# A change to a kernel

A Trainium2 kernel in raw Bass. Each change is traced through the code before it is run; then its result is given, and at the end why.

## The inputs

From the reference program:

~~~python
D_MODEL = 1024
BATCH = 1
SEQ = 512
DEPTH = 1
HEAD_DIM = 64
A_HEADS = 6
A_BRANCHES = ((128, 1), (512, 4), (2048, 16))
B_HEADS = 4
B_KEY_DIM = 32
B_VAL_DIM = 64
B_GATE_RANK = 16
B_GATE_TAU = 16.0
B_CHUNK = 16
C_HEADS = 6
C_BLOCK = 256
C_TOPK = 3
C_QCHUNK = 16
REL_BUCKETS = 32
REL_MAX_DIST = 2048
D_FF = 4 * D_MODEL
EPS = 1e-6
NEG_INF = -1e30
A_WIDTH = A_HEADS * HEAD_DIM
B_QK = B_HEADS * B_KEY_DIM
B_WIDTH = B_HEADS * B_VAL_DIM
C_WIDTH = C_HEADS * HEAD_DIM
MIX_WIDTH = A_WIDTH + B_WIDTH + C_WIDTH
IN_SIZES = (A_WIDTH, A_WIDTH, A_WIDTH, B_QK, B_QK, B_WIDTH, B_WIDTH, B_GATE_RANK, C_WIDTH, C_WIDTH, C_WIDTH)
IN_WIDTH = sum(IN_SIZES)
D_RNN = 1280
RNN_BLOCK = 64
N_RNN_BLOCKS = D_RNN // RNN_BLOCK
CONV_WIDTH = 4
LRU_C = 8.0
N_HEADS_MLA = 16
QK_NOPE = 64
QK_ROPE = 32
V_HEAD = 64
Q_LORA = 384
KV_LORA = 256
ROPE_THETA = 10000.0
Q_BLOCK = 128
D_FF_2 = 2816
FFN_CONV = 3
D_IN = D_RNN + Q_LORA + KV_LORA + QK_ROPE + 2 * D_MODEL
def setup_inputs(seed=0):
    out = dict(first_inputs(seed))
    for name, value in second_inputs(seed + 1).items():
        if name != "x":
            out[name + "_2"] = value
    return out
def setup_inputs(seed=0):
    import zlib
    import numpy as np
    out = dict(_drawn_inputs(seed))
    spreads = {}
    factors = {'norm1_w': 3.622,
     'gla_b_a': 4.137,
     'gla_norm_w': 8.0,
     'norm2_w': 3.366,
     'final_norm_w': 2.829,
     'b_ada_2': 3.409,
     'norm1_g_2': 8.0,
     'conv_b_2': 7.486,
     'b_gate_a_2': 64.0,
     'b_gate_x_2': 64.0,
     'q_norm_g_2': 8.0,
     'w_uq_2': 3.319,
     'kv_norm_g_2': 8.0,
     'norm2_g_2': 8.0,
     'ffn_conv_b_2': 33.593,
     'final_g_2': 7.708}
    for name, (base, spread) in spreads.items():
        noise = np.random.default_rng([zlib.crc32(name.encode()), seed]).standard_normal(out[name].shape)
        drawn = base * np.exp(spread * noise) if base else spread * noise
        out[name] = __import__('jax').numpy.asarray(drawn.astype(out[name].dtype))
    for name, factor in factors.items():
        out[name] = (out[name] * factor).astype(out[name].dtype)
    return out
~~~

## The kernel

This version passes the check below. Parts that the changes do not touch are left out, as marked.

~~~python
import math
from contextlib import ExitStack
import numpy as np
import concourse.bass as bass
from concourse import mybir
F32 = mybir.dt.float32
F32R = mybir.dt.float32r
I32 = mybir.dt.int32
ACT = mybir.ActivationFunctionType
ALU = mybir.AluOpType
AX_X = mybir.AxisListType.X
ds = bass.ds
P = 128
SEQ = 512
D_MODEL = 1024
KT = D_MODEL // P
# ... lines 17 to 20 left out
HEAD_DIM = 64
# ... lines 22 to 24 left out
REL_BUCKETS, REL_MAX_DIST = 32, 2048
# ... lines 26 to 30 left out
NB_B = 7
PAIRS = (A_HEADS + C_HEADS) // 2
TAB = SEQ + P
# ... lines 34 to 48 left out
N_MLA, NOPE, ROPE, VH, Q_LORA, KV_LORA = 16, 64, 32, 64, 384, 256
# ... lines 50 to 55 left out
LAG = 4
DOWN_KS = (8, 7, 7)
RNN_KS = (5, 5)
VEC_GROUPS = [
# ... lines 60 to 68 left out
VEC_ROWS = []
_at = 0
for _g in VEC_GROUPS:
    VEC_ROWS.append((_at, sum(n for _, n in _g)))
# ... lines 73 to 75 left out
N_VEC = _at
C_IDENT, C_STRIP = 0, P
# ... lines 78 to 83 left out
def shape_constants():
# ... lines 85 to 92 left out
    onehot = (bucket[None, :] == np.arange(REL_BUCKETS)[:, None]).astype(f32)
# ... lines 94 to 106 left out
    half = ROPE // 2
# ... lines 108 to 122 left out
class Steps:
    def __init__(self, eng, sem):
        self.eng, self.sem, self.before, self.k, self.at, self.inside = eng, sem, 0, 0, 0, False
# ... lines 126 to 128 left out
        self.k, self.at, self.per, self.inside = 0, per * i, per, True
    def leave(self, rounds):
        assert self.k == self.per, (self.k, self.per)
        self.before, self.k, self.at, self.inside = self.before + self.per * rounds, 0, 0, False
    def done(self, ins):
        self.k += 1
        ins.then_inc(self.sem, 1)
        self.eng.wait_ge(self.sem, self.at + (self.before + self.k))
# ... lines 137 to 141 left out
        self.n0, self.b0, self.nb, self.ks = Phase.slots, Phase.blocks, nb, ks
        Phase.slots += nb * len(ks)
        Phase.blocks += nb * counted
    def slot(self, n):
        return (self.n0 + n) % 2
    def bank(self, b):
        return (self.b0 + b) % 2
def hybrid_stack(nc, io, out):
    Phase.slots = Phase.blocks = 0
    ctx = ExitStack()
    with ctx:
        sems = {}
        def S(name):
            if name not in sems:
                sems[name] = ctx.enter_context(nc.semaphore(name))
            return sems[name]
# ... lines 158 to 171 left out
        Wraw = [keep(f"Wraw{i}", [P, KT, P]) for i in range(2)]
        WH = [keep(f"WH{i}", [P, KT, P], F32R) for i in range(2)]
        WL = [keep(f"WL{i}", [P, KT, P], F32R) for i in range(2)]
        const = keep("const", [P, N_CONST])
        ones = keep("ones", [P, P])
        half = keep("half", [P, TB])
        rtok = keep("rtok", [P, 6, TB])
        vec = keep("vec", [P, N_VEC])
# ... lines 180 to 189 left out
        ident = const[:, C_IDENT:C_IDENT + P]
# ... lines 191 to 218 left out
        def G(name, n=1):
            for sem, steps in (("gla_on_pe", ON_PE), ("gla_on_act", ON_ACT), ("gla_on_dve", ON_DVE)):
                if name in steps:
                    return S(sem), steps[name] + n
# ... lines 223 to 226 left out
        xn, vrows, onehot, maskt, relb, tabs, wa2 = region([
# ... lines 228 to 253 left out
        ps = ctx.enter_context(nc.psum_tensor("ps", [P, 8, SEQ], F32))
# ... lines 255 to 258 left out
        gB = Phase(NB_B)
# ... lines 260 to 281 left out
        s_raw = [S("raw0_loaded"), S("raw1_loaded")]
        s_hi, s_lo = S("weights_high"), S("weights_low")
        s_mm = S("block_multiplied")
        s_ev = S("block_evacuated")
# ... lines 286 to 290 left out
        for ph, dmas in ([(gB, 1), (gQK, 1), (gV, 1), (gOut, 3)] + [(g, 1) for pair in gFF for g in pair]
                         + [(gX, 1), (gGate, 1), (gLat, 1), (gRope, 3), (gPR, 1), (gVal, 1), (gHead, 9), (gPM, 1), (gOut2, 1),
                            (gUp, 1), (gDown, 1)]):
# ... lines 294 to 297 left out
        def landed(ph, j, i=0, per=2):
            slot = ph.slot(j)
            k = len([x for x in range(j + 1) if ph.slot(x) == slot])
            return s_raw[slot], i * (16 * loads[ph] * (per // 2)) + (slot_base[ph][slot] + 16 * loads[ph] * k)
        norms = [("n1", KT, 1, 1), ("n2", KT, 1, 2), ("n3", KT, 0, 2), ("n4", KT, 1, 2), ("nq", QT, 1, 0),
                 ("nkv", KVT, 1, 0), ("n5", KT, 1, 2), ("n6", KT, 0, 2)]
        def N(name, kind, v):
# ... lines 305 to 309 left out
            for other, tiles, split, running in norms:
                if other == name:
                    return S("norm_" + kind), v
                if other == "n1" and kind in ("squared", "added", "started", "summed") or other in ("n1", "n2") and kind == "scaled":
                    continue
                if other != "n4" or not apart:
                    v += {"root": running == 0, "mean": running > 0, "power": running > 0, "spread": running > 0, "squared": tiles,
# ... lines 317 to 322 stand in the diff
            def load(n, slot, pieces):
                if not isinstance(n, int) or n >= 2:
                    sp.wait_ge(s_lo, n - 1)
                for dst, src in pieces:
                    sp.dma_start(dst, src).then_inc(s_raw[slot], 16)
            def stream(ph, per, rounds, piece, first=0):
                def body(i):
# ... lines 330 to 332 left out
                repeat(sp, rounds, body)
            def cols(view, kts, at):
                return lambda i, j, slot: [(Wraw[slot][:, 0:kts, :], view[:, :, ds(at(i, j), P)])]
            sp.dma_start(ident, io["const_tile"][:, C_IDENT:C_IDENT + P]).then_inc(S("ident_loaded"), 16)
            x_rows = io["x"][0].rearrange("(t p) d -> p t d", p=P)
            sp.dma_start(vrows[0:KT, 0, :], io["norm1_w"].rearrange("(r c) -> r c", c=P)).then_inc(S("gain_loaded"), 16)
            w_in = wcols("w_in", 0, KT)
# ... lines 340 to 350 stand in the diff
                if g == 0:
                    continue
                for name, n in names:
                    if name.startswith("ffn_conv_w"):
                        src = io["ffn_conv_w_2"][int(name[-1])]
                    elif name == "conv_w_2":
                        src = io[name].rearrange("k c -> (k c)")
                    else:
                        src = io[name]
                    sp.dma_start(vrows[r:r + n, g, :], src.rearrange("(r c) -> r c", c=P)).then_inc(S("vec_loaded"), 16)
                    r += n
            b_load(2)
            for dst, src in ((onehot, io["const_onehot"]), (maskt, io["const_mask"]), (relb, io["rel_bias"]),
                             (wa2, io["gla_w_a2"])):
                sp.dma_start(dst[:], src).then_inc(S("tables_loaded"), 16)
            b_load(3)
            stream(gB, 2, NB_B // 2 - 2, cols(w_in, KT, lambda i, j: 2 * P * i + (COL_B + 4 * P + P * j)), first=4)
            sp.wait_ge(S("tabs_ready"), 2)
            sp.dma_start(tab_dram, tabs[:]).then_inc(S("tab_stored"), 16)
            stream(gB, 1, 1, cols(w_in, KT, lambda i, j: COL_B + P * (NB_B - 1)), first=NB_B - 1)
            bases = (COL_AQ, COL_AK, COL_CQ, COL_CK)
            def qk_load(c, i, j):
                slot = gQK.slot(j)
                load(gQK.n0 + c, slot, [(Wraw[slot][:], w_in[:, :, ds(P * i + bases[j], P)])])
# ... lines 375 to 377 left out
            for c in range(4 * PAIRS // 2):
                qk_load(c, c // 4, c % 4)
                if c == 11:
                    sp.wait_ge(*G("skewed", TB))
                    sp.dma_start(skew_dram, gskew[:].rearrange("p t h x -> p (t h x)")
                                 ).then_inc(S("gla_skew_stored"), 16)
                    sp.wait_ge(S("gla_skew_stored"), 16)
# ... lines 385 to 391 left out
            def strips(p):
                if p >= 2:
                    sp.wait_ge(S("a_logits"), 2 * TB * (p - 1))
# ... lines 395 to 397 left out
            for v in range(PAIRS):
                if v == 2:
                    sp.wait_ge(S("strips_stored"), 16)
# ... lines 401 to 417 left out
            sp.wait_ge(S("a_low"), PAIRS)
            def ff_group(o):
                for gi in range(2):
                    for half in range(2):
                        ph = gFF[gi][half]
                        def body(q, gi=gi, half=half, ph=ph):
                            for h in range(2):
                                for j in range(2):
                                    b = 4 * q + (2 * h + j)
                                    slot = ph.slot(j)
                                    if half == 0:
                                        src = ff1[:, :, ds(P * b + (2 * KT * P * o + KT * P * gi), P)]
                                    else:
                                        src = ff2[ds(2 * o + gi, 1), :, :, ds(P * b, P)].rearrange("g p k c -> (g p) k c")
                                    load(2 * FF_SLOTS * o + b + ph.n0, slot, [(Wraw[slot][:], src)])
                                for j in range(2):
                                    e, c = 2 * h + j, 4 * KT * o + 4 * q + (2 * KT * gi + KT * half + 2 * h + j)
                                    if not isinstance(c, int) or c >= ADA_DEEP:
                                        sp.wait_ge(S("ada_used"), c - 2)
# ... lines 437 to 444 left out
            def rnn_gates(t, par):
                if not isinstance(t, int) or t >= 2:
                    sp.wait_ge(S("rnn_gated"), t - 1)
# ... lines 448 to 453 left out
            sp.wait_ge(S("bd_cleared"), 2)
            sp.dma_start(posr[:], io["positions_2"].to_broadcast([P, SEQ])).then_inc(S("reset_loaded"), 16)
# ... lines 456 to 469 left out
            sp.wait_ge(S("rnn_low"), RT)
            sp.dma_start(posb[:], io["positions_2"].to_broadcast([P, SEQ])).then_inc(S("pos_loaded"), 16)
            stream(gLat, 2, (QT + KVT) // 2, cols(w_in2, KT, lambda i, j: 2 * P * i + (COL_LAT + P * j)))
            stream(gLat, 1, 1, cols(w_in2, KT, lambda i, j: COL_LAT + P * (QT + KVT - 1)), first=QT + KVT - 1)
            half = ROPE // 2
# ... lines 475 to 509 left out
            stream(gDown, 2 * len(DOWN_KS), KT // 2, lambda i, j, slot: [
                (Wraw[slot][:, 0:DOWN_KS[j % 3], :], downs[j % 3][:, :, ds(2 * P * i + P * (j // 3), P)])])
            y_rows = out[0].rearrange("(t p) d -> p t d", p=P)
            for t in range(TB):
                sp.wait_ge(S(f"rows_scaled{t % 2}"), t // 2 + 1)
                sp.dma_start(y_rows[:, t, :], yrow[:, t, :]).then_inc(S("stored"), 16)
            sp.wait_ge(S("stored"), 16 * TB)
        @block.gpsimd
        def _(pool):
            def low(n, slot, kts=KT):
                pool.wait_ge(s_hi, n + 1)
                nc.gpsimd.tensor_tensor(WL[slot][:, 0:kts, :], Wraw[slot][:, 0:kts, :],
                                        WH[slot][:, 0:kts, :].bitcast(F32), ALU.subtract).then_inc(s_lo, 1)
            def lows(ph, per, rounds, first=0, extra=0):
                def body(i):
                    for j in range(per):
                        low((per + extra) * i + (ph.n0 + first + j), ph.slot(first + j), ph.ks[(first + j) % len(ph.ks)])
                repeat(pool, rounds, body)
            def power(name, at=0):
                pool.wait_ge(*N(name, "mean", 1))
                nc.gpsimd.tensor_tensor(rtok[:, at + 1, :], rtok[:, at, :], half[:], ALU.pow).then_inc(S("norm_power"), 1)
            def half_power(h):
                t = slice(h * TB // 2, (h + 1) * TB // 2)
                pool.wait_ge(*N("n6", "mean", h + 1))
                nc.gpsimd.tensor_tensor(rtok[:, 1, t], rtok[:, 0, t], half[:, t], ALU.pow).then_inc(S("norm_power"), 1)
            nc.gpsimd.memset(half[:], -0.5).then_inc(S("half_set"), 1)
# ... lines 536 to 545 stand in the diff
            lows(gQK, 2, 2 * PAIRS // 2)
            def a_normalize(p, i):
                n, off = (i + 1) * P, i * (i + 1) // 2 * P
                pool.wait_ge(S("a_recip"), TB * p + i + 1)
                nc.gpsimd.tensor_scalar(LP[:, p % 2, 0, off:off + n], LP[:, p % 2, 0, off:off + n],
                                        astat[:, 2, p % 2, i, 0:1], None, ALU.mult).then_inc(S("a_normed0"), 1)
            for v in range(PAIRS):
                low(gV.n0 + v, gV.slot(v))
# ... lines 554 to 563 left out
            lows(gOut, 2, KT // 2 - 1, first=2)
            def ff_group(o):
                for gi in range(2):
                    for half in range(2):
                        ph = gFF[gi][half]
# ... lines 569 to 614 left out
        def _(act):
            own = Steps(act, S("scalar_steps"))
            A = nc.scalar.activation
            def high(ph, j, n, loaded, kts=KT):
# ... lines 619 to 622 left out
                A(WH[slot][:, 0:kts, :], Wraw[slot][:, 0:kts, :], ACT.Copy).then_inc(s_hi, 1)
            def highs(ph, per, rounds, first=0):
                def body(i):
                    for j in range(per):
                        high(ph, first + j, per * i + (ph.n0 + first + j), landed(ph, first + j, i, per),
                             ph.ks[(first + j) % len(ph.ks)])
                repeat(act, rounds, body)
            def ff_high(ph, j, o, p, at=0):
                per = FF_SLOTS
                sem, v = landed(ph, j)
                high(ph, j, 2 * FF_SLOTS * o + 2 * p + (ph.n0 + j), (sem, 16 * per * o + 16 * p + v))
            def squares(name, tiles, src):
                for k in range(tiles):
                    if k >= 2:
                        act.wait_ge(*N(name, "summed", k - 1))
                    A(T[k % 2][:], src(k), ACT.Square).then_inc(S("norm_squared"), 1)
            def square(name, k, j, there, at=0, acc=5, weight=None):
# ... lines 640 to 642 left out
                A(T[acc if isinstance(k, int) and k == 0 else at + j][:], xT[:, ds(k, 1), :].rearrange("p a t -> p (a t)"),
                  ACT.Square, **({} if weight is None else {"scale": vec[:, ds(k + VEC[weight], 1)]})
                  ).then_inc(N(name, "squared", 0)[0], 1)
            def root(name, sums, dim, dst=None, bank=2):
                act.wait_ge(*N(name, "summed", sums))
                A((rstd if dst is None else dst)[:], ps[:, bank, :], ACT.Sqrt, bias=epsc, scale=1.0 / dim
                  ).then_inc(S("norm_root"), 1)
            def norm_highs(name, tiles, dsts, shift=None):
                for k in range(tiles):
                    act.wait_ge(*N(name, "scaled", k + 1))
                    A(dsts(k), T[2 + k % 4][:], ACT.Copy if shift is None else ACT.Identity,
                      **({} if shift is None else {"bias": shift(k)})).then_inc(S("norm_high"), 1)
            def x_high(k):
                act.wait_ge(S("x_turned"), k + 1)
                A(actH[:, k, :], xT[:, k, :], ACT.Copy, scale=vec[:, VEC["norm1_w"] + k:VEC["norm1_w"] + k + 1]
                  ).then_inc(S("norm_high"), 1)
            def x_squares(n0, at, a, b, ts=range(TB)):
                for n, t in enumerate(ts, n0):
                    if n >= 5:
                        act.wait_ge(S("x_squared"), n - 4)
                    A(T[n % 5][:, 0:b - a], xn[:, t, a:b], ACT.Square, accum_out=rtok[:, at, t:t + 1]
                      ).then_inc(S("x_squared"), 1)
# ... lines 665 to 676 stand in the diff
            x_squares(1, 2, 0, 2 * part, range(2))
            x_high(4)
            x_high(5)
            x_squares(3, 2, 0, 2 * part, range(2, TB))
            x_high(6)
            x_high(7)
            act.wait_ge(S("x_loaded2"), 16)
# ... lines 684 to 687 left out
            highs(gB, 2, 1, first=2)
            act.wait_ge(S("vecs_turned"), len(VEC_GROUPS))
            A(cact[:], vec[:, VEC["c_2"]:VEC["c_2"] + KT], ACT.Silu).then_inc(S("c_ready"), 1)
            own.done(A(nsp[:, 1, :], vec[:, VEC["lru_param_2"]:VEC["lru_param_2"] + RT], ACT.Abs))
            A(nsp[:, 1, :], nsp[:, 1, :], ACT.Exp, scale=-1.0).then_inc(S("lru_exp"), 1)
            highs(gB, 2, NB_B // 2 - 2, first=4)
            highs(gB, 1, 1, first=NB_B - 1)
            highs(gQK, 2, 1)
            act.wait_ge(s_ev, gB.b0 + NB_B)
            act.wait_ge(S("gla_zmin"), 1)
            own.done(A(T[1][:], ps[:, 2, :], ACT.Abs, bias=vec[:, VEC["gla_b_a"]:VEC["gla_b_a"] + 1]))
            own.done(A(T[1][:], T[1][:], ACT.Exp, scale=-1.0))
            A(T[1][:], T[1][:], ACT.Ln, bias=ones[:, 0:1]).then_inc(S("gla_log"), 1)
            high(gQK, 2, gQK.n0 + 2, landed(gQK, 2, 0, 4))
# ... lines 702 to 717 left out
            def gla_chunk_decay():
                act.wait_ge(*G("prefixed", 1))
                A(gG[:, :, 1:], chunked(gpre[:, 2, :])[:, 1:, CHUNK - 1].unsqueeze(1).to_broadcast([P, B_VAL, CHUNKS - 1]),
                  ACT.Copy).then_inc(S("gla_on_act"), 1)
            def gla_scores_out():
                act.wait_ge(S("gla_summed"), SUM_GROUPS)
                A(T[5][:], ps[:, 2, :], ACT.Copy).then_inc(S("gla_on_act"), 1)
            def gla_keys_out():
                act.wait_ge(*G("keys_turned", 1))
                A(gkTok[:].rearrange("p t d -> p (t d)"), ps[:, 5, :], ACT.Copy).then_inc(S("gla_on_act"), 1)
# ... lines 728 to 768 left out
            for v in range(PAIRS):
# ... lines 770 to 772 left out
                if v == 0:
                    act.wait_ge(s_ev, gV.b0)
                if v >= 2:
                    act.wait_ge(S("v_turned"), v - 1)
                A(T[2 + v % 2][:], ps[:, gV.bank(v), :], ACT.Copy).then_inc(s_ev, 1)
# ... lines 778 to 810 left out
            for e in range(2):
                act.wait_ge(S("gla_out"), e + 1)
                A(actH[:, 2 * A_W // P + e, :], bT[:, 4 + e, :], ACT.Copy).then_inc(S("gla_high"), 1)
# ... lines 814 to 827 left out
            def gained_high(k):
                act.wait_ge(*((S("out_read"), k + 1) if k < KT - 1 else (s_mm, gOut.n0 + KT)))
                act.wait_ge(s_ev, gOut.b0 + k + 1)
# ... lines 831 to 915 left out
            def rnn_high(t, j):
                act.wait_ge(S("rnn_state"), t + (j + 1))
                A(UH[:, ds(t + j, 1), :].rearrange("p a t -> p (a t)"), rTh[:, j, :], ACT.Copy).then_inc(S("rnn_high"), 1)
            highs(gX, 2, RT // 2 - 1, first=2)
            highs(gGate, 2, 1)
            def gate_round(dst, t0, rnn=False, ahead=True):
                def evac(i, j, dst, t0):
# ... lines 923 to 925 left out
                def body(i):
# ... lines 927 to 945 left out
                    def between():
# ... lines 947 to 961 left out
            act.wait_ge(s_ev, gLat.b0 + QT)
# ... lines 963 to 967 left out
            act.wait_ge(s_ev, gLat.b0 + QT + KVT)
# ... lines 969 to 981 left out
            for b in range(0, 2 * TB, 2):
                act.wait_ge(S("m_valued"), b + 1)
                A(Vtok[b // 2][:, 0:SEQ], ps[:, b, :], ACT.Copy).then_inc(S("m_v_even"), 1)
            high(gHead, 1, gHead.n0 + 1, landed(gHead, 1))
            def keys_evac(p):
                for e in range(2):
                    q = slice(NOPE * e, NOPE * (e + 1))
                    act.wait_ge(S("m_k_made"), p + 1)
                    A(Kp[q, e, :], ps[q, 1, :], ACT.Copy).then_inc(S("m_k_ready"), 1)
# ... lines 991 to 1019 left out
            def merged_high(p, j):
                act.wait_ge(S("merged"), 2 * p + (j + 1))
                A(actH[:, ds(2 * p + j, 1), :].rearrange("p a t -> p (a t)"), T[j][:], ACT.Copy).then_inc(S("merged_high"), 1)
            def pm_round(p):
                for j in range(2):
                    sem, v = landed(gPM, 2 + j)
                    high(gPM, j, 2 * p + (gPM.n0 + 2 + j), (sem, 16 * p + v))
# ... lines 1027 to 1040 left out
            def up_high(t, j):
                act.wait_ge(S("up_product"), t + 1)
                A(UH[:, ds(t, 1), :].rearrange("p a t -> p (a t)"), act2[:, j, :], ACT.Copy).then_inc(S("up_high"), 1)
            def up_round(p):
                for j in range(2):
                    for h in range(2):
                        sem, v = landed(gUp, 2 * j + 2 + h)
                        high(gUp, h, 4 * p + (gUp.n0 + 2 * j + 2 + h), (sem, 32 * p + v))
# ... lines 1049 to 1074 left out
            def half_square(h):
                q = slice(h * SEQ // 2, (h + 1) * SEQ // 2)
                act.wait_ge(s_ev, gDown.b0 + KT + h)
# ... lines 1078 to 1080 left out
            def half_row_tile(h):
                q = slice(h * TB // 2, (h + 1) * TB // 2)
                act.wait_ge(S("y_turned"), KT + h)
                A(yrow[:, q, (KT - 1) * P:], ps[:, 5, h * SEQ // 2:(h + 1) * SEQ // 2].rearrange("p (t f) -> p t f", f=P),
                  ACT.Copy).then_inc(S("rows_turned"), 1)
            def scaled_row(h):
# ... lines 1087 to 1089 left out
                A(yrow[:, t, :], yrow[:, t, :], ACT.Copy, scale=rtok[:, 1, t:t + 1]).then_inc(S("rows_scaled1"), 1)
# ... lines 1091 to 1105 left out
        def _(dve):
# ... lines 1107 to 1110 left out
            def copies(ph, per, rounds, dst, first=0, by=None):
                def body(i):
                    for j in range(per):
                        n = per * i + (ph.n0 + first + j)
                        dve.wait_ge(s_mm, n + 1)
                        if by is None:
                            V.tensor_copy(dst(i, j), ps[:, ph.bank(first + j), :]).then_inc(s_ev, 1)
                        else:
                            V.tensor_tensor(dst(i, j), ps[:, ph.bank(first + j), :], by, ALU.mult).then_inc(s_ev, 1)
# ... lines 1120 to 1155 left out
            def norm_split(name, tiles, src, gain, dstL, dstH, shift=None, bank=2):
                for k in range(tiles):
# ... lines 1158 to 1161 left out
                    norm_scaled(name, k, src, gain, ps[:, bank, :])
                for k in range(tiles - 2, tiles):
                    low(name, k, dstL, dstH, shift)
            def norm_plain(src, gain, dst, by):
                for k in range(KT):
                    V.scalar_tensor_tensor(dst(k), src(k), gain(k), by, ALU.mult, ALU.mult).then_inc(S("norm_done"), 1)
# ... lines 1168 to 1170 left out
            def low(name, k, dstL, dstH, shift):
                dve.wait_ge(*N(name, "high", k + 1))
                t = T[2 + k % 4][:]
                if shift is None:
                    V.tensor_tensor(dstL(k), t, dstH(k).bitcast(F32), ALU.subtract).then_inc(S("norm_low"), 1)
                else:
                    V.scalar_tensor_tensor(dstL(k), t, shift(k), dstH(k).bitcast(F32), ALU.add, ALU.subtract
                                           ).then_inc(S("norm_low"), 1)
            def vectors(g, bank):
# ... lines 1180 to 1185 stand in the diff
                dve.wait_ge(S("x_transposed"), k + 1)
                V.tensor_copy(xT[:, k, :], ps[:, 4 + k % 4, :]).then_inc(S("x_turned"), 1)
            x_copy(0)
            for k in range(KT):
                if k + 1 < KT:
                    x_copy(k + 1)
                dve.wait_ge(*N("n1", "high", k + 1))
                V.scalar_tensor_tensor(actL[:, k, :], ps[:, 4 + k % 4, :], vcol("norm1_w", k), actH[:, k, :].bitcast(F32),
                                       ALU.mult, ALU.subtract).then_inc(S("norm_low"), 1)
            mean("n1")
# ... lines 1196 to 1209 stand in the diff
            own.done(V.tensor_scalar(sp0, sp1, 2.0, None, ALU.add))
            own.done(V.reciprocal(sp0, sp0))
            own.done(V.tensor_tensor(sp1, sp1, sp0, ALU.mult))
            own.done(V.tensor_tensor(sp2, sp1, sp1, ALU.mult))
            own.done(V.tensor_scalar(sp0, sp2, 1.0 / LOG_TERMS[0], 1.0 / LOG_TERMS[1], ALU.mult, ALU.add))
            for term in LOG_TERMS[2:]:
                own.done(V.tensor_tensor(sp0, sp0, sp2, ALU.mult))
                own.done(V.tensor_scalar(sp0, sp0, 1.0 / term, None, ALU.add))
            own.done(V.scalar_tensor_tensor(sp1, sp1, 2.0, sp0, ALU.mult, ALU.mult))
            own.done(V.tensor_scalar(sp0, vec[:, VEC["lru_param_2"]:VEC["lru_param_2"] + RT], -1.0, 0.0,
# ... lines 1220 to 1222 left out
            copies(gB, 2, NB_B // 2 - 1, lambda i, j: bT[:, ds(2 * i + (2 + j), 1), :].rearrange("p a t -> p (a t)"), first=2,
                   by=rstd[:])
            copies(gB, 1, 1, lambda i, j: bT[:, NB_B - 1, :], first=NB_B - 1, by=rstd[:])
            def qk_evac(n):
                i, j = divmod(n, 4)
                copies(gQK, 1, 1, lambda _, __: (qT, kT)[j % 2][:, i + PAIRS // 2 * (j // 2), :], first=n, by=rstd[:])
            dve.wait_ge(s_ev, gB.b0 + NB_B)
# ... lines 1230 to 1234 left out
            V.tensor_tensor(T[0][:], T[0][:], T[1][:], ALU.subtract).then_inc(S("gla_logsig"), 1)
# ... lines 1236 to 1304 left out
            def pair_low(pre, p, dstL, dstH):
                dve.wait_ge(S(pre + "_high"), p + 1)
                q = lambda t: t[:, ds(p, 1), :].rearrange("p a t -> p (a t)")
                V.tensor_tensor(q(dstL), ps[:, 7, :], q(dstH).bitcast(F32), ALU.subtract).then_inc(S(pre + "_low"), 1)
# ... lines 1309 to 1357 left out
            def gained_low(k):
                dve.wait_ge(*N("n2", "high", k + 1))
                V.scalar_tensor_tensor(actL[:, k, :], xT[:, k, :], vcol("norm2_w", k), actH[:, k, :].bitcast(F32),
                                       ALU.mult, ALU.subtract).then_inc(S("norm_low"), 1)
# ... lines 1362 to 1391 left out
            def ff_group(o):
                for gi in range(2):
                    one, two = gFF[gi]
                    def first(p, h, one=one, gi=gi):
# ... lines 1396 to 1402 left out
                        for j in range(2):
# ... lines 1404 to 1406 left out
                            V.tensor_tensor(u(UL), T[2 + j][:], u(UH).bitcast(F32), ALU.subtract).then_inc(S("hid_low"), 1)
# ... lines 1408 to 1494 left out
            def rnn_low(t, j):
                dve.wait_ge(S("rnn_high"), t + (j + 1))
                u = lambda b: b[:, ds(t + j, 1), :].rearrange("p a t -> p (a t)")
                V.tensor_tensor(u(UL), rTh[:, j, :], u(UH).bitcast(F32), ALU.subtract).then_inc(S("rnn_low"), 1)
# ... lines 1499 to 1561 left out
            dve.wait_ge(s_ev, gRope.b0 + 1)
# ... lines 1563 to 1565 left out
            dve.wait_ge(s_ev, gRope.b0 + 1)
# ... lines 1567 to 1618 left out
            def pm_round(i):
                for j in range(2):
# ... lines 1621 to 1625 left out
                    dve.wait_ge(s_ev, 2 * i + (gPM.b0 + j + 1))
                    V.tensor_tensor(T[j][:], T[j][:], m(gR), ALU.add).then_inc(S("merged"), 1)
                for j in range(2):
                    m = lambda t: t[:, ds(2 * i + j, 1), :].rearrange("p a t -> p (a t)")
                    dve.wait_ge(S("merged_high"), 2 * i + (j + 1))
                    V.tensor_tensor(m(actL), T[j][:], m(actH).bitcast(F32), ALU.subtract).then_inc(S("merged_low"), 1)
# ... lines 1632 to 1634 left out
            dve.wait_ge(s_ev, gOut2.b0 + KT)
# ... lines 1636 to 1638 left out
            def ffn_conv(t, j, h, dst, sem):
# ... lines 1640 to 1645 left out
                V.scalar_tensor_tensor(dst[:, j, 2:SEQ], ps[:, gUp.bank(h), 0:SEQ - 2], w(FFN_CONV - 3),
                                       dst[:, j, 2:SEQ], ALU.mult, ALU.add).then_inc(S(sem), 1)
            def up_pair(t, j):
# ... lines 1649 to 1655 left out
                V.tensor_tensor(u(UL), act2[:, j, :], u(UH).bitcast(F32), ALU.subtract).then_inc(S("up_low"), 1)
# ... lines 1657 to 1662 left out
            def down_round(i):
                for j in range(2):
# ... lines 1665 to 1669 left out
                    dve.wait_ge(s_ev, 2 * i + (gDown.b0 + j + 1))
# ... lines 1671 to 1676 left out
            def last_added(k, h, bank, added, done):
# ... lines 1678 to 1681 left out
                dve.wait_ge(s_ev, gDown.b0 + added)
# ... lines 1683 to 1708 left out
        def _(pe):
            MM = nc.tensor.matmul
# ... lines 1711 to 1714 left out
            def block_product(ph, n, j, q, actin, k0, ready, evac, after=None, read=None, tokens=slice(0, SEQ)):
                kts, last = ph.ks[q], q == len(ph.ks) - 1
                slot, bank = ph.slot(len(ph.ks) * j + q), ph.bank(j)
                pe.wait_ge(s_lo, n + 1)
                if q == 0:
                    for sem, v in evac:
                        pe.wait_ge(sem, v)
                for k in range(kts):
                    if ready is not None:
                        pe.wait_ge(*ready(k0 + k))
# ... lines 1725 to 1745 left out
            x_in = lambda part, k: (actH, actL)[part][:, k, :]
# ... lines 1747 to 1751 left out
            def norm_columns(k, bank):
                for t in range(TB):
                    mm = MM(ps[:, bank, t:t + 1], T[k][:, t * P:(t + 1) * P], ones[:, 0:1], start=True, stop=True)
# ... lines 1755 to 1761 left out
            def spread(name, ready, bank=2, at=1):
                pe.wait_ge(*ready)
                for t in range(TB):
                    mm = MM(ps[:, bank, t * P:(t + 1) * P], rtok[:, at, t:t + 1].to_broadcast([P, P]), ident,
                            start=True, stop=True)
                mm.then_inc(S("norm_spread"), 1)
            def keep_clock(n, bank=7):
                for _ in range(n):
                    MM(ps[:, bank, 0:P], ident, ones[:], start=True, stop=True)
            def norm_factors(name):
                sum_first(name)
                keep_clock(4)
                sum_last(name)
# ... lines 1775 to 1781 stand in the diff
                    for j, at in ((0, step), (1, step - lag)):
# ... lines 1783 to 1789 stand in the diff
                        if j == 0:
                            pe.wait_ge(*ready(k))
                        mm = three(ps[:, ph.bank(j), :], WH[ph.slot(j)][:, k, :], WL[ph.slot(j)][:, k, :], actin(0, k),
                                   actin(1, k), at == 0, at == KT - 1)
                        if at == KT - 1:
                            mm.then_inc(s_mm, 1)
            pe.wait_ge(S("ones_set"), 1)
            for _ in range(8):
# ... lines 1798 to 1805 stand in the diff
                pe.wait_ge(S(f"x_loaded{k * X_PARTS // KT}"), 16)
                if k >= 4:
                    pe.wait_ge(S("x_turned"), k - 3)
                    pe.wait_ge(*N("n1", "low", k - 3))
                for t in range(TB):
                    mm = nc.tensor.transpose(ps[:, 4 + k % 4, t * P:(t + 1) * P], xn[:, t, k * P:(k + 1) * P], ident)
                mm.then_inc(S("x_transposed"), 1)
            for k in range(KT // 2):
                turn_x(k)
            def x_between(step):
# ... lines 1816 to 1834 stand in the diff
            products(gB, 1, 1, x_in, first=NB_B - 1)
            def gla_turn_values():
                for e in range(2):
                    for t in range(TB):
                        mm = nc.tensor.transpose(ps[:, 5 + e, t * P:(t + 1) * P], bT[:, 2 + e, t * P:(t + 1) * P], ident)
                    mm.then_inc(S("gla_on_pe"), 1)
            def gla_sum(u):
                pe.wait_ge(S("gla_weighted"), GLA_GROUP * (u + 1))
                for g in range(GLA_GROUP):
                    d, rows = GLA_GROUP * u + g, SUM_ROWS * (GLA_GROUP - 1 - g)
                    first = d if u else 0
                    mm = MM(chunked(ps[rows:rows + SUM_ROWS, 2, :])[:, :, first:], headsum(SUM_GROUPS - 1 - u),
                            chunked(gqk[:, d % (2 * GLA_GROUP), :])[:, :, first:], start=(u == 0), stop=(u == SUM_GROUPS - 1))
                mm.then_inc(S("gla_summed"), 1)
            def gla_turn_scores():
                pe.wait_ge(*G("scores_out", 1))
                for t in range(TB):
                    mm = nc.tensor.transpose(ps[:, 3, t * P:(t + 1) * P], T[5][:, t * P:(t + 1) * P], ident)
# ... lines 1853 to 1855 left out
                for t in range(TB):
                    mm = nc.tensor.transpose(ps[:, 5, t * P:(t + 1) * P], gKc[:, t * P:(t + 1) * P], ident)
# ... lines 1858 to 1902 left out
            def gla_between(n):
                def after(k):
                    if n == 0 and k == 1:
                        pe.wait_ge(s_ev, gB.b0 + NB_B)
                        MM(ps[:, 2, :], wa2[:], bT[0:B_RANK, NB_B - 1, :], start=True, stop=True).then_inc(S("gla_z"), 1)
# ... lines 1908 to 1928 left out
            def turn_values(v):
                pe.wait_ge(s_ev, gV.b0 + v + 1)
# ... lines 1931 to 2002 left out
            def ff_group(o):
                for gi in range(2):
# ... lines 2005 to 2012 left out
                    pair_product(one, n + one.n0, x_in, n2, lambda j: [(S("x_added"), blocks - 1 + j) if blocks
                                                                       else (s_ev, gOut.b0 + KT - 1 + j)],
                                 between=None if blocks else n2_factors)
# ... lines 2016 to 2041 left out
            def rnn_gate(t, j):
                pe.wait_ge(S(f"rnn_weights{j}"), t * 32 + 64)
                pe.wait_ge(s_ev, t + (gX.b0 + j + 1))
# ... lines 2045 to 2048 left out
                MM(ps[:, 3 + 2 * j, :], BDx[:, j, :], x, start=True, stop=True).then_inc(S("rnn_gated"), 1)
# ... lines 2050 to 2072 left out
            for k in range(KVT):
                slot = gVal.slot(k)
                pe.wait_ge(s_lo, gVal.n0 + k + 1)
                for b in ((*range(2, 2 * TB), 0, 1), range(2 * TB))[k]:
                    if k == 0 and b == 0:
                        pe.wait_ge(s_ev, gPR.b0 + KT)
# ... lines 2079 to 2086 left out
            def pair_products(p):
                slot = gHead.slot(p)
                wh, wl = WH[slot], WL[slot]
                pe.wait_ge(s_lo, gHead.n0 + p + 1)
# ... lines 2091 to 2139 left out
            def merge(k):
                for j in range(2):
                    slot = gPM.slot(j)
                    if k == 0:
                        pe.wait_ge(s_lo, gPM.n0 + j + 1)
# ... lines 2145 to 2178 left out
            pair_product(gUp, gUp.n0, x_in, lambda k: N("n5", "low", k + 1), lambda j: [(s_ev, gOut2.b0 + KT - 1 + j)],
                         lag=LAG)
# ... lines 2181 to 2219 left out
            def half_product(q, h):
                j = n * (KT - 1) + q
                slot, bank, t = gDown.slot(j), gDown.bank(KT - 1 + h), slice(h * SEQ // 2, (h + 1) * SEQ // 2)
                pe.wait_ge(s_lo, gDown.n0 + j + 1)
                if q == 0:
                    pe.wait_ge(s_ev, gDown.b0 + KT - 2 + h)
# ... lines 2226 to 2266 left out
~~~

## The check

Each version is built for the chip and then run in the instruction-level simulator with its race detector on. The run must end, and the outputs must be finite and agree with the reference within bounds. A version can fail by a data race, a semaphore race, a deadlock, NaN or inf, wrong values, a read of memory that it has not written, or a refusal by the build. The simulator fills memory that was never written with NaN and refuses most reads of bytes that still belong to an earlier tile.

## Change 1, to the kernel above

~~~diff
--- before.py
+++ after.py
@@ -317,6 +317,8 @@
                           "added": (tiles - running) * (running > 0), "started": running == 2,
                           "summed": 1 if running else tiles, "done": tiles * (1 - split)}.get(kind, tiles * split)
         FF_SLOTS = 2 * KT
+        def tab_half(h):
+            return ps[0:2 * PAIRS, 7, 0:TAB // 2] if h == 0 else ps[0:2 * PAIRS, 4, 0:TAB // 2]
         block = ctx.enter_context(nc.Block())
         @block.sync
         def _(sp):
@@ -340,11 +342,18 @@
             b_cols = cols(w_in, KT, lambda i, j: COL_B + P * j)
             def b_load(j):
                 load(gB.n0 + j, gB.slot(j), b_cols(0, j, gB.slot(j)))
+            def first_load(half, sem):
+                k = slice(half * KT // 2, (half + 1) * KT // 2)
+                (dst, src), = b_cols(0, 0, gB.slot(0))
+                sp.dma_start(dst[:, k, :], src[:, k, :]).then_inc(sem, 16)
             for h in range(X_PARTS):
                 q = slice(h * D_MODEL // X_PARTS, (h + 1) * D_MODEL // X_PARTS)
                 sp.dma_start(xn[:, :, q], x_rows[:, :, q]).then_inc(S(f"x_loaded{h}"), 16)
-                if h < 2:
-                    b_load(h)
+                if h == 0:
+                    first_load(0, S("first_loaded"))
+                elif h == 1:
+                    first_load(1, s_raw[gB.slot(0)])
+                    b_load(1)
             sp.dma_start(const[:, P:N_CONST], io["const_tile"][:, P:N_CONST]).then_inc(S("const_loaded"), 16)
             for g, names in enumerate(VEC_GROUPS):
                 r = 0
@@ -536,10 +545,17 @@
             nc.gpsimd.memset(ones[:], 1.0).then_inc(S("ones_set"), 1)
             nc.gpsimd.memset(gqk[:], 0.0).then_inc(S("gla_cleared"), 1)
             nc.gpsimd.memset(gpre[:], 0.0).then_inc(S("gla_cleared"), 1)
+            pool.wait_ge(S("half_set"), 1)
+            slot = gB.slot(0)
+            pool.wait_ge(S("first_high"), 1)
+            nc.gpsimd.tensor_tensor(WL[slot][:, 0:KT // 2, :], Wraw[slot][:, 0:KT // 2, :],
+                                    WH[slot][:, 0:KT // 2, :].bitcast(F32), ALU.subtract).then_inc(S("first_low"), 1)
+            pool.wait_ge(s_hi, gB.n0 + 1)
+            nc.gpsimd.tensor_tensor(WL[slot][:, KT // 2:KT, :], Wraw[slot][:, KT // 2:KT, :],
+                                    WH[slot][:, KT // 2:KT, :].bitcast(F32), ALU.subtract).then_inc(s_lo, 1)
+            lows(gB, 1, 1, first=1)
             nc.gpsimd.memset(gG[:], 0.0).then_inc(S("gla_cleared"), 1)
             nc.gpsimd.memset(gskew[:], 0.0).then_inc(S("gla_cleared"), 1)
-            pool.wait_ge(S("half_set"), 1)
-            lows(gB, 2, 1)
             power("n1")
             lows(gB, 2, NB_B // 2 - 1, first=2)
             lows(gB, 1, 1, first=NB_B - 1)
@@ -665,12 +681,16 @@
             part = D_MODEL // X_PARTS
             act.wait_ge(S("ones_set"), 1)
             A(T[5][:, 0:1], ones[:, 0:1], ACT.Copy).then_inc(S("x_squared"), 1)
-            highs(gB, 1, 1)
+            slot = gB.slot(0)
+            act.wait_ge(S("first_loaded"), 16)
+            A(WH[slot][:, 0:KT // 2, :], Wraw[slot][:, 0:KT // 2, :], ACT.Copy).then_inc(S("first_high"), 1)
             act.wait_ge(S("vecs_turned"), 1)
             x_high(0)
             x_high(1)
+            act.wait_ge(*landed(gB, 0))
+            A(WH[slot][:, KT // 2:KT, :], Wraw[slot][:, KT // 2:KT, :], ACT.Copy).then_inc(s_hi, 1)
+            x_high(2)
             highs(gB, 1, 1, first=1)
-            x_high(2)
             x_high(3)
             act.wait_ge(S("x_loaded0"), 16)
             act.wait_ge(S("x_loaded1"), 16)
@@ -1180,6 +1200,10 @@
                 at, n = VEC_ROWS[g]
                 dve.wait_ge(S("vec_transposed"), g + 1)
                 V.tensor_copy(vec[:, at:at + n], ps[:, bank, 0:n]).then_inc(S("vecs_turned"), 1)
+            def other_vectors(bank):
+                at, n = VEC_ROWS[1][0], sum(n for _, n in VEC_ROWS[1:])
+                dve.wait_ge(S("vec_transposed"), len(VEC_GROUPS))
+                V.tensor_copy(vec[:, at:at + n], ps[:, bank, 0:n]).then_inc(S("vecs_turned"), len(VEC_GROUPS) - 1)
             vectors(0, 3)
             dve.wait_ge(S("vecs_turned"), 1)
             def x_copy(k):
@@ -1196,14 +1220,13 @@
             dve.wait_ge(*N("n1", "spread", 1))
             own.done(V.tensor_copy(rstd[:], ps[:, 2, :]))
             copies(gB, 2, 1, lambda i, j: bT[:, j, :], by=rstd[:])
-            for g in range(1, len(VEC_GROUPS)):
-                vectors(g, 2 + g)
+            other_vectors(3)
             dve.wait_ge(S("vecs_turned"), len(VEC_GROUPS))
             dve.wait_ge(S("tabs_made"), 1)
             dve.wait_ge(S("tables_loaded"), 64)
             for h in range(2):
                 q = slice(h * TAB // 2, (h + 1) * TAB // 2)
-                V.scalar_tensor_tensor(tabs[:, q], ps[0:2 * PAIRS, (7, 2)[h], 0:TAB // 2], math.sqrt(HEAD_DIM), maskt[:, q],
+                V.scalar_tensor_tensor(tabs[:, q], tab_half(h), math.sqrt(HEAD_DIM), maskt[:, q],
                                        ALU.mult, ALU.add).then_inc(S("tabs_ready"), 1)
             sp0, sp1, sp2 = nsp[:, 0, :], nsp[:, 1, :], nsp[:, 2, :]
             dve.wait_ge(S("lru_exp"), 1)
@@ -1775,7 +1798,10 @@
                 keep_clock(5)
                 spread(name, N(name, "power", 1))
                 keep_clock(7)
-            def pair_product(ph, n, actin, ready, evac, order=range(KT), lag=KT, between=None):
+            def pair_product(ph, n, actin, ready, evac, order=range(KT), lag=KT, between=None,
+                             split=None):
+                if split is None:
+                    split = lambda j: (s_lo, n + j + 1)
                 for step in range(KT + lag):
                     if between is not None:
                         between(step)
@@ -1783,7 +1809,7 @@
                         if not 0 <= at < KT:
                             continue
                         if at == 0:
-                            pe.wait_ge(s_lo, n + j + 1)
+                            pe.wait_ge(*split(j))
                             for sem, v in evac(j):
                                 pe.wait_ge(sem, v)
                         k = order[at]
@@ -1798,8 +1824,8 @@
                 MM(ps[:, 3, 0:P], ones[:], ones[:], start=True, stop=True)
             pe.wait_ge(S("ident_loaded"), 16)
             def turn_vectors(g, bank):
-                n = VEC_ROWS[g][1]
-                nc.tensor.transpose(ps[:, bank, 0:n], vrows[0:n, g, :], ident[0:n, 0:n]).then_inc(S("vec_transposed"), 1)
+                n, at = VEC_ROWS[g][1], VEC_ROWS[g][0] - VEC_ROWS[min(g, 1)][0]
+                nc.tensor.transpose(ps[:, bank, at:at + n], vrows[0:n, g, :], ident[0:n, 0:n]).then_inc(S("vec_transposed"), 1)
             pe.wait_ge(S("gain_loaded"), 16)
             turn_vectors(0, 3)
             def turn_x(k):
@@ -1816,19 +1842,23 @@
                 if step in (2, 4):
                     turn_x(step + 2)
                     turn_x(step + 3)
+            def first_between(step):
+                x_between(step)
+                if step == KT // 2:
+                    pe.wait_ge(s_lo, gB.n0 + 1)
             n1 = lambda k: N("n1", "low", k + 1)
-            pair_product(gB, gB.n0, x_in, n1, lambda j: [], lag=LAG, between=x_between)
+            pair_product(gB, gB.n0, x_in, n1, lambda j: [], lag=LAG, between=first_between,
+                         split=lambda j: (s_lo, gB.n0 + 2) if j else (S("first_low"), 1))
             spread("n1", N("n1", "power", 1))
             pe.wait_ge(S("const_loaded"), 16)
             pe.wait_ge(S("vec_loaded"), 16 * sum(len(g) for g in VEC_GROUPS[1:]))
             pe.wait_ge(S("x_turned"), KT)
             pe.wait_ge(S("vecs_turned"), 1)
             for g in range(1, len(VEC_GROUPS)):
-                turn_vectors(g, 2 + g)
+                turn_vectors(g, 3)
             pe.wait_ge(S("tables_loaded"), 64)
-            pe.wait_ge(s_ev, gB.b0 + 1)
             for h in range(2):
-                mm = MM(ps[0:2 * PAIRS, (7, 2)[h], 0:TAB // 2], relb[:], onehot[:, h * TAB // 2:(h + 1) * TAB // 2],
+                mm = MM(tab_half(h), relb[:], onehot[:, h * TAB // 2:(h + 1) * TAB // 2],
                         start=True, stop=True)
             mm.then_inc(S("tabs_made"), 1)
             products(gB, 2, NB_B // 2 - 1, x_in, first=2)
~~~

### Trace

1. The hunks, in the diff's order.
- `tab_half(h)`: rows 0:12 of `ps`, bank 7 for h=0 and bank 4 for h=1, columns 0:320.
- SP: load 0 of `gB` becomes two DMAs of four k-tiles each, the first on `first_loaded`, the second on `s_raw[slot 0]`. `b_load(1)` keeps its place.
- Pool: low 0 becomes two halves (`first_low`, then `s_lo`). Low 1 follows, and the `gG` and `gskew` memsets move after them.
- ACT: high 0 becomes two halves (`first_high`, then `s_hi`), interleaved with `x_high`.
- DVE: `other_vectors(3)` copies all later vector groups at once and adds `len(VEC_GROUPS) - 1` to `vecs_turned`. The table reads use `tab_half`.
- PE: `pair_product` gains `split`; `turn_vectors` writes bank 3 at column offsets; `first_between` is new; the `s_ev` wait before the tables goes, and the table banks change.

2. SP counts. Before, load 0 put 16 on `s_raw[0]`. Now `first_load(1, s_raw[gB.slot(0)])` puts the same 16 there, so `landed(gB, 0)` = 16 and `landed(gB, 2)` = 32 still fit. `first_loaded` has one DMA of 16 and its printed waiter asks for 16, so two transfers never share one threshold. The destinations are k-tiles 0:4 and 4:8, which are disjoint. `cols` returns a one-element list of a pair, so `(dst, src), =` unpacks it; slicing the middle axis of both gives [128, 4, 128] on each side.

3. Who overwrites Wraw slot 0? `b_load(2)` waits `s_lo >= 1`, but does that cover the first half's readers? ACT's first half precedes `first_high`; Pool's first low waits `first_high`; Pool's second low, behind it on the queue, raises `s_lo`. The Trainium skill's GPSIMD page says that a core takes instruction N+1 when it finishes its share of N, and that completion needs all eight cores. So completion of the second low means that every core finished its share of the first. Both DMAs have landed by then as well, through `first_loaded` and `landed(gB, 0)`. The overwrite is ordered.

The cores' lack of a barrier does no harm between the two lows: they touch different k-tiles and neither reads what the other writes.

4. Pool operands. The first low reads Wraw and WH 0:4 after `first_high` 1, the second 4:8 after `s_hi` 1. Low 1 is `lows(gB, 1, 1, first=1)`: n = 1, slot 1, waits `s_hi >= 2`. `s_lo` thus runs 1, 2, and the next `lows(..., first=2)` continues at 3. All operands are in SBUF. `gla_cleared` still counts gqk, gpre, gG, gskew in that order. The late memsets still precede `power("n1")` on Pool, and `half_set` is still waited before `power` reads `half`.

5. ACT order: first half, `x_high(0)`, `x_high(1)`, second half (`s_hi` = 1), `x_high(2)`, high 1 (`s_hi` = 2), `x_high(3)`. `norm_high` still rises in k order 0, 1, 2, 3. The `T[5]` write before is untouched.

6. PE trips of `pair_product` with lag 4.
- Step 0: j=0, at=0, waits `first_low` 1 and then n1 low 1; uses WH/WL tile 0.
- Steps 1 to 3 use tiles 1 to 3, all in the first half.
- Step 4: `first_between` runs before the products. It calls `x_between(4)`, then waits `s_lo >= gB.n0 + 1`; only then is tile 4 used. In the same step j=1 starts and `split(1)` waits `s_lo >= 2`.
- Steps 5 to 7 use tiles 5 to 7, and at step 7 `ready(7)` asks for n1 low 8. Steps 8 to 11 finish j=1.

No tile of the second half is read under the first-half wait alone. Other callers get the default `(s_lo, n + j + 1)`, the old expression.

7. Can these waits form a cycle? `turn_x(0..3)` runs without consumer waits. DVE copies x0 and x1, takes high 1, makes low 1, copies x2, takes high 2, makes low 2, copies x3. `x_high(2)` stands behind the second-half high, which needs only a DMA. Low 3 follows high 3. DVE's `x_copy(4)` then needs `x_transposed` 5, issued by PE in step 2: `turn_x(4)` wants low 1 and `turn_x(5)` low 2, both already made. `x_high(3)` needs x3 copied and load 1, then low 4 follows. PE step 3 wants low 4, and step 4's `turn_x(6)` and `turn_x(7)` want lows 3 and 4. The `s_lo` 1 and 2 waits then rest on Pool, which rests on ACT's `s_hi` 1 and 2; both are issued before ACT meets `x_loaded0`. No cycle. SP's `b_load(2)` and `b_load(3)` wait for `s_lo` 1 and 2, so the tables arrive.

8. Vectors in bank 3. For g=0, `at` = 0, as before. For g≥1, `at` is the group's start minus group 1's start. DVE copies columns 0:n into `vec[:, at:at+n]` with n the sum of the remaining counts. The advance of `_at` is left out; `vec` is sized `N_VEC = _at`, consistent with consecutive groups.

Could the columns pass 512? The old code put groups in banks 2+g and then tables in banks 7 and 2 with DVE reading the vectors first, so g reached at most 4 without one overwriting another. Each transpose takes at most 128 rows, so at most 4 × 128 = 512 columns: one bank at most.

Each transpose clears written-bits for the bank but, per the skill's PSUM page, not data, and nothing accumulates there. Earlier groups' columns survive.

9. Ordering in bank 3. PE waits `vecs_turned` 1, so group 0's read is finished before bank 3 is rewritten. DVE waits `vec_transposed >= len(VEC_GROUPS)` before the single read, so PE is not writing the bank then. The only printed later write of bank 3 is `gla_turn_scores`, far behind. ACT's wait for `vecs_turned >= len` is met by 1 + (len − 1), and it implies that the whole copy is complete.

10. The increment above 1. The skill's overview says that compute semaphores go by 1, while the other printed engine increments are all 1. Is `then_inc(..., len(VEC_GROUPS) - 1)` refused? Nothing printed shows whether the builder refuses a larger engine increment; this remains an open point, not a shown fault.

11. Tables in banks 7 and 4 without the `s_ev` wait. The old wait protected bank 2, which DVE reads into `rstd`; the tables no longer go there. The next printed write of bank 2 is `gla_z`, behind `s_ev` gB.b0 + NB_B. Do banks 4 and 7 still have readers? `x_copy` and the `actL` instruction read them. PE waited `x_turned` KT, and at step 7 n1 low 8, so both reads of every tile are complete before `relb` is multiplied. DVE reads the results after `tabs_made`, incremented by the second matmul, and matmuls complete in order.

Later writes of banks 4 and 7: the following gB blocks use banks 0 and 1, and the first GLA step waits for all gB evacuations, the last of which DVE issues after the table reads. Removing the wait also does not free bank 0 early in the printed code: `block_product` keeps its `evac` waits, though the body of `products` is left out.

12. Legality and names. `tab_half` gives [12, 320] in one bank for matmul output and one PSUM input for DVE. The new locals `slot` hide no printed argument. Three semaphore names are added; the total cannot be formed from the printed lines.

13. Weighing. The riskiest new access is PE's read of WL tile 4, closed by `pe.wait_ge(s_lo, gB.n0 + 1)` at step 4; next is the write of banks 4 and 7, closed by the n1 low 8 wait. The one residue is the multi-count increment, a possible refusal only. The forecast is a pass.

Verdict before the run: it passes the check (chance of passing: 84 in 100).

### Result

The version passed the check. It also gave the right result on a Trainium2 chip.

## Why change 1 passed

A near version failed with a data race:

~~~text
PsumBankConflict: PSUM bank conflict (core 0): DVE READ(ps) and the earlier PE WRITE(ps) both use PSUM bank 3, partitions 0-31, and nothing orders them: the earlier instruction is PE instruction #99 and engine DVE is only synchronized with PE instructions through #94.
Prior Instruction I-7143 :  PE Matmult out=[dt.float32@ps_set+1728:[[4096, 12], [1, 320]]] in=[dt.float32@onehot_98_set+320:[[640, 32], [1, 320]], dt.float32@relb_100_set:[[12, 32], [1, 12]]] start_tensor_calc=True stop_tensor_calc=True tile_size=(32, 32) tile_position=(0, 0)  update:S[tabs_made]++1
[cut]
~~~

From that version to this one:

~~~diff
--- before.py
+++ after.py
@@ -319,5 +319,5 @@
         FF_SLOTS = 2 * KT
         def tab_half(h):
-            return ps[0:2 * PAIRS, 7, 0:TAB // 2] if h == 0 else ps[0:2 * PAIRS, 3, SEQ - TAB // 2:SEQ]
+            return ps[0:2 * PAIRS, 7, 0:TAB // 2] if h == 0 else ps[0:2 * PAIRS, 4, 0:TAB // 2]
         block = ctx.enter_context(nc.Block())
         @block.sync
@@ -1201,4 +1201,8 @@
                 dve.wait_ge(S("vec_transposed"), g + 1)
                 V.tensor_copy(vec[:, at:at + n], ps[:, bank, 0:n]).then_inc(S("vecs_turned"), 1)
+            def other_vectors(bank):
+                at, n = VEC_ROWS[1][0], sum(n for _, n in VEC_ROWS[1:])
+                dve.wait_ge(S("vec_transposed"), len(VEC_GROUPS))
+                V.tensor_copy(vec[:, at:at + n], ps[:, bank, 0:n]).then_inc(S("vecs_turned"), len(VEC_GROUPS) - 1)
             vectors(0, 3)
             dve.wait_ge(S("vecs_turned"), 1)
@@ -1217,6 +1221,5 @@
             own.done(V.tensor_copy(rstd[:], ps[:, 2, :]))
             copies(gB, 2, 1, lambda i, j: bT[:, j, :], by=rstd[:])
-            for g in range(1, len(VEC_GROUPS)):
-                vectors(g, 2 + g)
+            other_vectors(3)
             dve.wait_ge(S("vecs_turned"), len(VEC_GROUPS))
             dve.wait_ge(S("tabs_made"), 1)
@@ -1822,6 +1825,6 @@
             pe.wait_ge(S("ident_loaded"), 16)
             def turn_vectors(g, bank):
-                n = VEC_ROWS[g][1]
-                nc.tensor.transpose(ps[:, bank, 0:n], vrows[0:n, g, :], ident[0:n, 0:n]).then_inc(S("vec_transposed"), 1)
+                n, at = VEC_ROWS[g][1], VEC_ROWS[g][0] - VEC_ROWS[min(g, 1)][0]
+                nc.tensor.transpose(ps[:, bank, at:at + n], vrows[0:n, g, :], ident[0:n, 0:n]).then_inc(S("vec_transposed"), 1)
             pe.wait_ge(S("gain_loaded"), 16)
             turn_vectors(0, 3)
@@ -1853,5 +1856,5 @@
             pe.wait_ge(S("vecs_turned"), 1)
             for g in range(1, len(VEC_GROUPS)):
-                turn_vectors(g, 2 + g)
+                turn_vectors(g, 3)
             pe.wait_ge(S("tables_loaded"), 64)
             for h in range(2):
~~~

The place where it could most easily have broken is the sharing of PSUM banks between the table matmuls and the vector copies. In the near version `tab_half(1)` was `ps[0:2 * PAIRS, 3, SEQ - TAB // 2:SEQ]`. The message's `ps_set+1728` is 3 × 512 + 192, that is bank 3 from column 192. Group 1 was also turned into bank 3 by `turn_vectors(g, 2 + g)`, and `vectors(g, 2 + g)` read it after waiting only for `vec_transposed` 2. Before the table matmuls PE waited for `tables_loaded`, which says nothing about that read. So PE #99 could write the bank while DVE read it, with DVE synchronized only through #94. The reading instruction is likely the group 1 copy; the part of the message shown does not name it.

The columns need not overlap. By the message and the Trainium skill's PSUM page, two engines in one bank and quadrant must be ordered.

Here all later groups go to bank 3 and the second table half to bank 4. DVE reads those groups from bank 3 once, after `dve.wait_ge(S("vec_transposed"), len(VEC_GROUPS))`, and no table matmul writes bank 3. Bank 4's older DVE readers are finished because PE has waited for `x_turned` KT and n1 low 8.

In the kernel before the change the tables used banks 7 and 2, and `pe.wait_ge(s_ev, gB.b0 + 1)` ordered bank 2.

The trace in hindsight. Steps 9 and 11 decided it: bank 3 is read after every transpose, and banks 4 and 7 are free by low 8.

Step 9 is false in "The only printed later write of bank 3 is `gla_turn_scores`": `rnn_gate` also writes `ps[:, 3 + 2 * j, :]`, which is bank 3 at j=0. It comes behind `pe.wait_ge(s_ev, t + (gX.b0 + j + 1))`, a count that DVE's evacuations after that read must complete, so the conclusion stands.

The doubt in step 10 is settled: the build accepted `len(VEC_GROUPS) - 1` as an increment, and the chip run was right, although the skill's overview says compute semaphores go by 1.

Step 8 inferred consecutive groups and step 11 left the body of `products` open; both rested on left-out lines. Step 13 ranked the WL tile above the bank sharing in which the near version failed.

To carry over. When a change moves a PSUM result to another bank, list each other engine's accesses to that bank and quadrant, disjoint columns included, and find the wait that orders each one against the new write.
